# A change to a kernel

A Trainium2 kernel in raw Bass. Each change is traced through the code before it is run; then its result is given, and at the end why.

## The inputs

From the reference program:

~~~python
D_MODEL = 1024
BATCH = 1
SEQ = 256
DEPTH = 1
N_HEADS = 8
N_KV = 2
HEAD_DIM = 64
HPG = N_HEADS // N_KV
NSA_WIDTH = N_HEADS * HEAD_DIM
KV_WIDTH = N_KV * HEAD_DIM
ROPE_DIM = HEAD_DIM // 4
ROPE_THETA = 500000.0
CMP_BLOCK = 32
CMP_STRIDE = 16
SLC_BLOCK = 64
N_SLC = 16
WINDOW = 512
Q_BLOCK = 128
PHI_HIDDEN = 256
N_BRANCH = 3
LRU_WIDTH = D_MODEL
LRU_BLOCKS = 8
LRU_BD = LRU_WIDTH // LRU_BLOCKS
LRU_C = 8.0
CONV_W = 4
D_FF = 4 * D_MODEL
EPS = 1e-6
NEG = -1e30
FORCE_SCORE = 1e4
COL_WIDTHS = (NSA_WIDTH,) + (KV_WIDTH,) * 6 + (N_BRANCH * N_HEADS, LRU_WIDTH, LRU_WIDTH, 2 * D_MODEL)
IN_COLS = sum(COL_WIDTHS)
DEPTH_2 = 2
D_FF_2 = 2816
D_MIX = D_MODEL
N_KV_HEADS = 2
GROUP = N_HEADS // N_KV_HEADS
ATTN_W = N_HEADS * HEAD_DIM
KV_W = N_KV_HEADS * HEAD_DIM
CONV_CH = D_MIX - ATTN_W
CONV_WIDTH = 31
WINDOW_2 = 128
BLOCK = 128
ROT_DIM = HEAD_DIM // 4
PLE_DIM = 256
IN_W = ATTN_W + 2 * KV_W + 2 * CONV_CH
_drawn_inputs = setup_inputs
def setup_inputs(seed=0):
    out = dict(first_inputs(seed))
    for name, value in second_inputs(seed + 1).items():
        if name != "x":
            out[name + "_2"] = value
    return out
def setup_inputs(seed=0):
    import zlib
    import numpy as np
    out = dict(_drawn_inputs(seed))
    spreads = {}
    factors = {'norm1_w': 6.987,
     'q_norm_w': 8.0,
     'k_norm_w': 8.0,
     'phi_k_pos': 8.0,
     'phi_v_pos': 64.0,
     'conv_b': 3.979,
     'lru_ba': 22.187,
     'lru_bx': 8.0,
     'norm2_w': 3.159,
     'ffn1_norm_2': 8.0,
     'mix_norm_2': 3.561,
     'sinks_2': 44.008,
     'conv_ln_g_2': 37.936,
     'conv_ln_b_2': 43.544,
     'attn_out_norm_2': 46.048,
     'conv_out_norm_2': 48.432,
     'ffn2_norm_2': 8.0,
     'ple_norm_2': 59.728,
     'final_norm_2': 8.677,
     'conv_b_2': 8.0}
    for name, (base, spread) in spreads.items():
        noise = np.random.default_rng([zlib.crc32(name.encode()), seed]).standard_normal(out[name].shape)
        drawn = base * np.exp(spread * noise) if base else spread * noise
        out[name] = __import__('jax').numpy.asarray(drawn.astype(out[name].dtype))
    for name, factor in factors.items():
        out[name] = (out[name] * factor).astype(out[name].dtype)
    return out
~~~

## The kernel

This version passes the check below. Parts that the changes do not touch are left out, as marked.

~~~python
from contextlib import ExitStack
import numpy as np
import concourse.bass as bass
from concourse import mybir
F32 = mybir.dt.float32
F32R = mybir.dt.float32r
I32 = mybir.dt.int32
ALU = mybir.AluOpType
ACT = mybir.ActivationFunctionType
AX_X = mybir.AxisListType.X
P = 128
S = 256
TT = S // P
D = 1024
KD = D // P
COLS = 512
UNIT_K = 2
EPS = 1e-6
NEG = -1e30
HEADS, HD, KV = 8, 64, 2
# ... lines 21 to 24 left out
CMP_BLOCK, CMP_STRIDE = 32, 16
NCMP = (S - CMP_BLOCK) // CMP_STRIDE + 1
ROWS_C = KV * NCMP
KPHI = CMP_BLOCK * HD // P
PHI = 256
# ... lines 30 to 39 left out
KC = CONV // P
QUAD = P // KC
PHI_PART = P // QUAD
# ... lines 43 to 51 left out
STAGE, SPLIT = 8, 4
# ... lines 53 to 62 left out
class Count:
    def __init__(self, const, terms=()):
        self.const, self.terms = const, [t for t in terms if t[0] is not None and t[1]]
    def __add__(self, n):
        return Count(self.const + n, self.terms)
    def slot(self, n):
        assert all(c % n == 0 for _, c in self.terms)
        return self.const % n
    def lap(self, n):
        assert all(c % n == 0 for _, c in self.terms)
        return Count(self.const // n, [(r, c // n) for r, c in self.terms])
    def value(self, times=1):
        v = self.const * times
        for r, c in self.terms:
            v = r * (c * times) + v
        return v
def wait(eng, sem, count, times=1):
    v = count.value(times)
    if not isinstance(v, int) or v > 0:
        eng.wait_ge(sem, v)
class Plan:
# ... lines 84 to 92 left out
    def at(self, name, k=0, layer=None, step=None, per_step=0):
        n, looped = self.start[name]
        assert looped == (layer is not None), name
        return Count(n + k, [(layer, self.per_layer), (step, per_step)])
def units_of(k_tiles, per=UNIT_K):
    return k_tiles // per
U = units_of(KD)
# ... lines 100 to 110 left out
UNITS = Plan(_U1, _U2)
# ... lines 112 to 140 left out
class Chain:
    def __init__(self, eng, sem):
        self.eng, self.sem, self.n = eng, sem, 0
    def note(self, ins):
        self.n += 1
        ins.then_inc(self.sem, 1)
        return Count(self.n)
    def after(self, count):
        wait(self.eng, self.sem, count)
    def link(self, ins):
        self.after(self.note(ins))
# ... lines 152 to 181 left out
def build(nc, a, consts, out, layers=LAYERS):
    ctx = ExitStack()
    with ctx:
        def sb(name, shape, dt=F32, stack=ctx):
            return stack.enter_context(nc.sbuf_tensor(name, shape, dt))
        def sem(name):
            return ctx.enter_context(nc.semaphore(name))
# ... lines 189 to 209 left out
        at = SBUF_FIRST + free_at_start - nc.sbuf_bytes_remaining
        if at % LINE:
            sb("pad", [P, LINE - at % LINE], mybir.dt.uint8)
        stage = sb("stage", [P, STAGE, UNIT_K, COLS])
        w_hi = sb("w_hi", [P, SPLIT, UNIT_K, COLS], F32R)
        w_lo = sb("w_lo", [P, SPLIT, UNIT_K, COLS], F32R)
# ... lines 216 to 278 left out
        ysq = sm2[:, 0, :].rearrange("p (n s) -> p n s", n=KC)
# ... lines 280 to 284 left out
        mlp.close()
        g_hi = sb("g_hi", [P, KF2, S], F32R, stack=lay)
        g_lo = sb("g_lo", [P, KF2, S], F32R, stack=lay)
        hid2 = sb("hid2", [P, 2, TT, HALFW], stack=lay)
        silu = sb("silu", [P, 2, TT, HALFW], stack=lay)
        sig = sb("sig", [P, TT, COLS], stack=lay)
        pcur = sb("pcur", [P, TT, PLE], stack=lay)
        pl_hi = sb("pl_hi", [P, KPLE, S], F32R, stack=lay)
        pl_lo = sb("pl_lo", [P, KPLE, S], F32R, stack=lay)
        e_ple = sb("e_ple", [P, TT, D], stack=lay)
        gn = sb("gn", [P, D], stack=lay)
        u_t = sb("u_t", [P, 2 * KC, TAPS2 - 1 + S], stack=lay)
# ... lines 297 to 302 stand in the diff
        quad_ident = vec1[:, 0:QUAD]
        lay.close()
        merged, sq = xs, xs[:, :, 0:12 * HD]
        phi_w = [th[:, :, :], phi_own[:, :, :], p_t[:, 1, :].rearrange("p (k n) -> p k n", n=PHI)] + [
            xs[:, i, :].rearrange("p (k n) -> p k n", n=PHI) for i in range(2)]
        den2 = xs[:, :, :].rearrange("p t (f s) -> p (t f) s", s=S)
        acc = [ctx.enter_context(nc.psum_tensor(f"acc{i}", [P, TT, COLS], F32)) for i in range(2)]
        turns = ctx.enter_context(nc.psum_tensor("turns", [P, 2, 512], F32))
        turn = [turns[:, i, :] for i in range(2)]
        pair = ctx.enter_context(nc.psum_tensor("pair", [P, 2, 512], F32))
        score, outp = pair[:, 0, :], pair[:, 1, :]
        s_x = [sem(f"s_x{c}") for c in range(KD // UNIT_K)]
        s_blank = sem("s_blank")
        first_rows = [sem(f"first_rows{i}") for i in range(2)]
        s_ident = sem("s_ident")
        s_table = sem("s_table")
        s_norm = sem("s_norm")
        s_part_hi, s_part_lo = sem("s_part_hi"), sem("s_part_lo")
        s_const = sem("s_const")
        s_vecs2 = sem("s_vecs2")
        s_small = sem("s_small")
        s_raw = sem("s_raw")
        s_late = sem("s_late")
        s_zero = sem("s_zero")
        s_pcur = sem("s_pcur")
# ... lines 328 to 333 stand in the diff
        turn_hi = sem("turn_hi")
        turn_free = [sem(f"turn_free{i}") for i in range(2)]
        score_done, score_free = sem("score_done"), sem("score_free")
        out_done, out_free = sem("out_done"), sem("out_free")
        dve_chain = sem("dve_chain")
        s_squares = sem("s_squares")
        s_rstd = sem("s_rstd")
        s_sqattn = sem("s_sqattn")
        s_rattn = sem("s_rattn")
        s_qscale = sem("s_qscale")
        s_sums, s_roots = sem("s_sums"), sem("s_roots")
# ... lines 345 to 388 left out
        s_group_sum = sem("s_group_sum")
# ... lines 390 to 429 left out
        def evacuated(eng, name, layer=None):
            n = CHUNKS.at(name, 0, layer)
            wait(eng, acc_free[n.slot(2)], n.lap(2) + 1)
        def turn_read(eng, name, k, layer=None):
            n = TURNS.at(name, k, layer)
            wait(eng, turn_free[n.slot(2)], n.lap(2) + 1)
        def wide_sides(name, i, layer=None):
            d = CHUNKS.at(name, 0, layer).slot(2)
            return (acc[d], pair) if i % 2 == 0 else (acc[1 - d], turns)
        def wide_done(eng, name, i, layer=None, step=None):
            wait(eng, unit_used, UNITS.at(name, (i + 1) * U, layer, step, 2 * U))
# ... lines 441 to 444 left out
        def turns_read(eng, name, count, layer=None):
# ... lines 446 to 456 left out
        def _(sp):
            def load(name, source, layer=None, step=None, per_step=0, k=0, units=None):
                for i in units if units is not None else range(N_UNITS[name]):
                    n = UNITS.at(name, i + k, layer, step, per_step)
                    t = tiles_of(name)
                    src = source(i * t, t)
                    if n.const >= STAGE:
                        wait(sp, lo_done, n + (1 - STAGE))
                    sp.dma_start(stage[:, n.slot(STAGE), 0:t, 0:width(name)],
                                 src).then_inc(landed[n.slot(STAGE)], 16)
# ... lines 467 to 480 left out
            for i in range(U):
                x_quarter(i)
                if i < 2:
                    sp.dma_start(stage[:, i, 0:1, :], source(i * UNIT_K, 1)).then_inc(first_rows[i], 16)
                    sp.dma_start(stage[:, i, 1:2, :], source(i * UNIT_K + 1, 1)).then_inc(landed[i], 16)
# ... lines 486 to 544 left out
        def _(pool):
            pool.memset(blank, 0.0).then_inc(s_blank, 1)
            wait(pool, unit_used, Count(N_UNITS["ks"]))
# ... lines 548 to 563 left out
            wait(pool, s_rstd, RSTD.at("norm2", 1))
            for l in range(LAYERS):
                pool.dma_start(rawt[:, l, :], a["conv_w_2"][l].rearrange("j (r p) -> (j r) p", p=P)).then_inc(s_raw, 16)
            wait(pool, s_h, RESIDUAL.at("d", 3))
            p_rows = a["p_2"].rearrange("l o (t p) n -> p (l o t) n", p=P)
            for layer in range(layers):
                if layer:
                    wait(pool, turn_hi, HI_TURNS.at("Lp", 1, layer - 1))
                pool.dma_start(pcur[:, :, :], p_rows[:, layer * TT:(layer + 1) * TT, :]).then_inc(s_pcur, 16)
                if not layer:
                    pool.memset(u_t[:, :, :], 0.0).then_inc(s_zero, 1)
                    pool.memset(mean, 1.0 / CONV).then_inc(s_zero, 1)
# ... lines 576 to 581 stand in the diff
                pool.wait_ge(s_att_sums, 2 * layer + 1)
                pool.tensor_tensor(att_sums[:, 2 * S:3 * S], att_sums[:, 0:S], att_sums[:, S:2 * S],
                                   ALU.add).then_inc(s_att_sums, 1)
            pool.wait_ge(s_emb, layers)
            pool.dma_start(gn[:, :], a["final_norm_2"].partition_broadcast(P)).then_inc(s_late, 16)
            pool.wait_ge(s_late, 16 * (layers + 1))
            pool.wait_ge(s_zero, 3)
        @block.scalar
        def _(act):
            def split(name, layer=None, step=None, per_step=0, k=0, units=None):
                for i in units if units is not None else range(N_UNITS[name]):
                    n = UNITS.at(name, i + k, layer, step, per_step)
                    wait(act, landed[n.slot(STAGE)], n.lap(STAGE) + 1, 16)
                    if n.const >= SPLIT:
                        wait(act, unit_used, n + (1 - SPLIT))
                    t, w = tiles_of(name), width(name)
                    act.activation(w_hi[:, n.slot(SPLIT), 0:t, 0:w], stage[:, n.slot(STAGE), 0:t, 0:w],
                                   ACT.Copy).then_inc(hi_done, 1)
            def chunk_done(name, layer=None, step=None, k=0):
                wait(act, unit_used, UNITS.at(name, k * N_UNITS[name] + N_UNITS[name], layer, step, 2 * N_UNITS[name]))
# ... lines 602 to 615 left out
            def rows_scaled(dst, src, func, at="rstd"):
                for t in range(TT):
                    at_t = STATS[at] + t
                    ins = act.activation(dst(t), src(t), func, scale=stat[:, at_t:at_t + 1])
                return ins
            def rms_boundary(last, norm, dst, gain, first, residual, layer=None, done=0):
                n_last, a = N_UNITS[last], min(3, N_UNITS[last] // 2)
                split(last, layer, units=range(done, min(n_last, a + 3)))
                early = 1 if n_last < SPLIT else 0
# ... lines 625 to 682 left out
            def split_in_parts(i):
                n = UNITS.at("ks", i)
                for q, done in [(0, s_part_hi), (1, hi_done)]:
                    if q == 0:
                        act.wait_ge(first_rows[i], 16)
                    else:
                        wait(act, landed[n.slot(STAGE)], n.lap(STAGE) + 1, 16)
                    act.activation(w_hi[:, n.slot(SPLIT), q, :], stage[:, n.slot(STAGE), q, :],
# ... lines 691 to 802 left out
            act.activation(ghid[:, :], score, ACT.Copy).then_inc(score_free, 1)
# ... lines 804 to 936 left out
            def swiglu(f, after, layer, ahead=0):
# ... lines 938 to 973 left out
                after()
# ... lines 975 to 996 left out
            for layer in range(layers):
# ... lines 998 to 1032 left out
                n = TURNS.at("Latt1v", 0, layer)
                wait(act, turn_done, n + 1)
                act.activation(mixt2[:, 0:2, P:S], turn[n.slot(2)][:, 0:2 * P].rearrange("p (n q) -> p n q", q=P),
                               ACT.Copy).then_inc(turn_free[n.slot(2)], 1)
                split("Lca", layer, units=range(3, U))
                split("Lple0", layer)
                joint_exps_t("Latt", 2, 0, pt2, layer)
                b = chunk_done("Lcg", layer)
                rows_scaled(lambda t: sig[:, t, :], lambda t: acc[b][:, t, :], ACT.Sigmoid).then_inc(acc_free[b], 1)
                split("Lple1", layer)
                split("Lout_a0", layer, units=[0])
                act.wait_ge(s_zero, 3)
# ... lines 1045 to 1055 stand in the diff
                    for p in (2 * k, 2 * k + 1):
                        at = V2["attn"] + p
                        ins = act.activation(x_hi[:, p, :], mixt2[:, p, :], ACT.Copy, scale=vec2[:, layer, at:at + 1])
# ... lines 1059 to 1065 stand in the diff
                    pair_of = slice(2 * half, 2 * half + 2)
                    act.activation(ysq[:, pair_of, :], y[:, pair_of, :], ACT.Square).then_inc(s_ysq, 1)
                rows = stat[:, STATS["attn"]:STATS["attn"] + TT]
                n = TURNS.at("Lrows", 0, layer)
                wait(act, turn_done, n + 1)
                act.activation(rows, turn[n.slot(2)][:, 0:TT], ACT.Sqrt, bias=eps).then_inc(s_rattn, 1)
                split("Lout_c0", layer, units=[0])
                for half in range(2):
                    group_squares(half, s_centred, Count(half + 1, [(layer, 2)]))
                wait(act, score_done, SCORES.at("Lsum", 2, layer))
                act.activation(sig[:, 0, 0:S], score[:, 0:S], ACT.Sqrt, bias=eps).then_inc(score_free, 1)
                act.activation(warm(2), eps, ACT.Silu)
                split("Lout_c0", layer, units=[1])
                def silu_rows(n):
                    wait(act, s_yn, Count(n // 2 + 1, [(layer, 2)]))
                    act.activation(y[:, n, :], y[:, n, :], ACT.Silu, scale=vec2[:, layer, V2["ln_g"] + n:V2["ln_g"] + n + 1],
                                   bias=vec2[:, layer, V2["ln_b"] + n:V2["ln_b"] + n + 1]).then_inc(s_silu, 1)
                def rows_hi(n):
                    wait(act, s_silu, Count(n + 1, [(layer, KC)]))
# ... lines 1085 to 1093 left out
                group_squares(0, s_silu, Count(2, [(layer, KC)]))
                rows_hi(3)
                group_squares(1, s_silu, Count(4, [(layer, KC)]))
                split("Lout_c1", layer, units=[0])
                act.activation(warm(3), eps, ACT.Sqrt)
                wait(act, score_done, SCORES.at("Lsum", 3, layer))
                act.activation(stat[:, STATS["conv"]:STATS["conv"] + TT], score[:, 0:TT], ACT.Sqrt,
# ... lines 1101 to 1111 left out
                act.activation(sig[:, :, :], acc[b][:, :, :], ACT.Sigmoid).then_inc(s_sigs, 1)
# ... lines 1113 to 1125 left out
                if layer + 1 < layers:
                    b = chunk_done("Lgate1", layer)
                    for q in range(2):
                        cols = slice(q * HALFW, (q + 1) * HALFW)
                        act.activation(sig[:, :, cols], acc[b][:, :, cols], ACT.Sigmoid).then_inc(s_sigs, 1)
            b = CHUNKS.at("Lgate1", 0, layers - 1).slot(2)
            act.wait_ge(s_rows, 1)
            act.activation(sig[:, 0, :], acc[b][:, 0, :], ACT.Sigmoid).then_inc(s_sigs, 1)
# ... lines 1134 to 1136 left out
            act.activation(sig[:, 1, 0:HALFW], acc[b][:, 1, 0:HALFW], ACT.Sigmoid).then_inc(s_sigs, 1)
# ... lines 1138 to 1140 left out
            act.activation(sig[:, 1, HALFW:], acc[1 - b][:, 0, 0:HALFW], ACT.Sigmoid).then_inc(s_sigs, 1)
# ... lines 1142 to 1151 left out
        def _(dve):
            chain = Chain(dve, dve_chain)
            link, note, after = chain.link, chain.note, chain.after
            def split(name, layer=None, step=None, per_step=0, k=0, units=None):
                for i in units if units is not None else range(N_UNITS[name]):
                    n = UNITS.at(name, i + k, layer, step, per_step)
                    wait(dve, hi_done, n + 1)
                    t, w = tiles_of(name), width(name)
                    dve.tensor_tensor(w_lo[:, n.slot(SPLIT), 0:t, 0:w], stage[:, n.slot(STAGE), 0:t, 0:w],
                                      w_hi[:, n.slot(SPLIT), 0:t, 0:w].bitcast(F32), ALU.subtract).then_inc(lo_done, 1)
            def chunk_done(name, layer=None):
                wait(dve, unit_used, UNITS.at(name, N_UNITS[name], layer))
# ... lines 1164 to 1174 left out
            def rms_boundary(parts, norm, hi, lo, gain, first, layer=None, at=None, before=lambda: None, done=0):
# ... lines 1176 to 1181 left out
                early = 1 if n_last < SPLIT else 0
# ... lines 1183 to 1193 left out
            def turned_lo(hi, lo, name, k, gain=None, layer=None, step=None, per_step=0, at=None):
# ... lines 1195 to 1198 left out
                if gain is None:
                    dve.tensor_tensor(lo[:, bass.ds(at, 2), :], bank, hi[:, bass.ds(at, 2), :].bitcast(F32),
                                      ALU.subtract).then_inc(turn_free[n.slot(2)], 1)
                else:
                    for i in range(2):
                        ins = dve.scalar_tensor_tensor(lo[:, at + i, :], bank[:, i, :], gain[:, at + i:at + i + 1],
                                                       hi[:, at + i, :].bitcast(F32), ALU.mult, ALU.subtract)
# ... lines 1206 to 1210 left out
            def add_residual(name, c, scale, layer=None):
# ... lines 1212 to 1221 left out
                dve.sem_inc(s_h, 1)
            def rotate(x, table, tmp, x1_x2, between=lambda i: None):
                lo, hi = x1_x2
                dve.tensor_tensor(tmp[0], hi, table(2), ALU.mult)
                done = note(dve.tensor_tensor(tmp[1], lo, table(3), ALU.mult))
                between(0)
                after(done)
                dve.tensor_tensor(lo, lo, table(0), ALU.mult)
                done = note(dve.tensor_tensor(hi, hi, table(1), ALU.mult))
                between(1)
                after(done)
# ... lines 1233 to 1240 left out
            def joint_maxima(name, m, s, exps, mask, neg, layer=None, of_sink=None, halfway=lambda: None):
                heads_in, w = joint_heads(m)
                per = heads_in // 2
                wait(dve, score_done, SCORES.at(name, m + 1, layer))
# ... lines 1245 to 1258 left out
                if of_sink is None:
                    dve.sem_inc(s_negm, 1)
# ... lines 1261 to 1284 left out
            def mixed_in(name, m, mixed, layer=None):
                n = TURNS.at(f"{name}{m}v", 0, layer)
                wait(dve, turn_done, n + 1)
                if m == 0:
                    dst, src = mixed[:, :, 0:P], turn[n.slot(2)][:, :].rearrange("p (n q) -> p n q", q=P)
                else:
                    dst = mixed[:, 2 * (m - 1):2 * m, P:S]
                    src = turn[n.slot(2)][:, 0:2 * P].rearrange("p (n q) -> p n q", q=P)
                if name != "win":
                    ins = dve.tensor_copy(dst, src)
                else:
                    ins = dve.tensor_tensor(dst, dst, src, ALU.add)
                ins.then_inc(turn_free[n.slot(2)], 1)
            def vector_in(k, plan, done, free, bank, dst, cols):
# ... lines 1299 to 1301 left out
                dve.sem_inc(s_vec, 1)
            vector_in(0, SCORES, score_done, score_free, score, vec1[:, 0:KD], KD)
            gain = vec1[:, V1["norm1"]:V1["norm1"] + KD]
            def split_in_parts(i):
                n = UNITS.at("ks", i)
                dve.wait_ge(s_part_hi, i + 1)
                dve.tensor_tensor(w_lo[:, n.slot(SPLIT), 0, :], stage[:, n.slot(STAGE), 0, :],
                                  w_hi[:, n.slot(SPLIT), 0, :].bitcast(F32), ALU.subtract).then_inc(s_part_lo, 1)
                wait(dve, hi_done, n + 1)
                dve.tensor_tensor(w_lo[:, n.slot(SPLIT), 1, :], stage[:, n.slot(STAGE), 1, :],
                                  w_hi[:, n.slot(SPLIT), 1, :].bitcast(F32), ALU.subtract).then_inc(lo_done, 1)
# ... lines 1313 to 1321 left out
            vector_in(1, SCORES, score_done, score_free, score[:, KD:], vec1[:, KD:], NV1 - KD)
# ... lines 1323 to 1341 left out
            def zj_sum(i):
                turn_read(dve, "z", i)
                zi = z[:, 2 * i:2 * i + 2, :]
                src = bass.AP(zi.tensor, zi.offset, [zi.ap[0], [2, KPHI], [S, KV], [CMP_STRIDE, NCMP]])
                pos = vec1[:, V1["pos_" + "kv"[i]]:V1["pos_" + "kv"[i]] + KPHI]
                dve.tensor_tensor(zj[:, i, :, 0:ROWS_C].rearrange("p j (g n) -> p j g n", g=KV), src, pos.unsqueeze(2).unsqueeze(3).to_broadcast([P, KPHI, KV, NCMP]),
# ... lines 1348 to 1352 left out
            def conv_tap(j, i):
# ... lines 1354 to 1356 left out
                else:
                    after(tap_done[j - 1, i])
# ... lines 1359 to 1365 left out
                if j < TAPS1 - 1:
                    tap_done[j, i] = note(ins)
# ... lines 1368 to 1395 left out
            def lru_rest(k):
                dve.wait_ge(s_lruhi, k + 1)
                dve.tensor_tensor(lru_lo[:, 2 * k:2 * k + 2, :], xc[:, 2 * k:2 * k + 2, :],
                                  lru_hi[:, 2 * k:2 * k + 2, :].bitcast(F32), ALU.subtract).then_inc(s_lrulo, 1)
# ... lines 1400 to 1417 left out
            squared = note(dve.scalar_tensor_tensor(sq, qk_flat, 1.0 / HD, qk_flat, ALU.mult, ALU.mult))
            split("xr0", units=[3])
            after(squared)
# ... lines 1421 to 1427 left out
            scaled = note(dve.tensor_tensor(heads, heads, ss.unsqueeze(2).to_broadcast([P, TT * 12, HD]), ALU.mult))
            split("xr1", units=[1])
            after(scaled)
# ... lines 1431 to 1510 left out
            dve.tensor_tensor(pcf, pcf, pmx.unsqueeze(2).to_broadcast([P, TT * HEADS, NCMP]), ALU.subtract).then_inc(s_pcm, 1)
# ... lines 1512 to 1578 left out
            dve.sem_inc(s_mixo, 1)
            split("lru0", units=[3])
            for k in range(2):
                split("nsa0", units=[k])
                dve.wait_ge(s_nsahi, k + 1)
                dve.tensor_tensor(nsa_lo[:, 2 * k:2 * k + 2, :], mixt[:, 2 * k:2 * k + 2, :],
                                  nsa_hi[:, 2 * k:2 * k + 2, :].bitcast(F32), ALU.subtract).then_inc(s_nsalo, 1)
# ... lines 1586 to 1623 left out
            def ff_lo(i, step=None):
                wait(dve, s_hid_hi, HIDDEN.at("ff", i + 1, None, step, 2))
                at = 4 * i if step is None else step * 8 + 4 * i
                dve.tensor_tensor(f_lo[:, bass.ds(at, 4), :], hid1[:, i % 2, :, :].rearrange("p t (n s) -> p (t n) s", s=S),
                                  f_hi[:, bass.ds(at, 4), :].bitcast(F32), ALU.subtract).then_inc(s_hid_lo, 1)
# ... lines 1629 to 1649 left out
            wait(dve, score_done, SCORES.at("taps", 1))
            by_quad = score[:, 0:LAYERS * P].rearrange("p (l j i k h) -> p l j i k h", l=LAYERS, i=2, k=2, h=2)
# ... lines 1652 to 1657 left out
            by_row = score[:, 0:LAYERS * P].rearrange("p (l r) -> p l r", l=LAYERS)
# ... lines 1659 to 1669 left out
            link(dve.tensor_scalar(a1, a1, 1.5 * 2 ** 23, None, ALU.subtract))
# ... lines 1671 to 1681 left out
            def swiglu(f, layer, between=lambda i: None, ahead=0):
# ... lines 1683 to 1698 left out
                def hid_lo(i, step=None):
                    wait(dve, s_hid_hi, HIDDEN.at(f"L{f}_hid", i + 1, layer, step, 2))
                    at = 2 * i if step is None else step * 4 + 2 * i
                    dve.tensor_tensor(g_lo[:, bass.ds(at, 2), :], hid2[:, i % 2, :, :],
                                      g_hi[:, bass.ds(at, 2), :].bitcast(F32), ALU.subtract).then_inc(s_hid_lo, 1)
                half_r = note(dve.tensor_scalar(ffn, stat[:, 0:TT], 0.5, None, ALU.mult))
# ... lines 1705 to 1724 left out
                dve.sem_inc(acc_free[CHUNKS.at(f"L{f}_up0", 0, layer).slot(2)], 1)
                after(half_r)
# ... lines 1727 to 1740 left out
            dve.sem_inc(acc_free[b], 1)
            for layer in range(layers):
# ... lines 1743 to 1748 left out
                def diagonals(i):
                    if i == U:
                        wait(dve, unit_used, UNITS.at(f"La_up{UPS - 1}", U, layer))
# ... lines 1752 to 1770 left out
                wait(dve, s_krows, Count(1, [(layer, 1)]))
                rotate_heads(HEADS, HEADS + KV, rope2, qk2, ropet2).then_inc(s_qk, 1)
                wait(dve, s_qk, Count(3, [(layer, 2)]))
# ... lines 1774 to 1790 left out
                for t in range(TT):
                    ins = dve.tensor_scalar(sig[:, t, :], sig[:, t, :], stat[:, t:t + 1], None, ALU.mult)
                link(ins)
                b = chunk_done("Lca", layer)
                dve.tensor_tensor(u[:, :, :], acc[b][:, :, :], sig[:, :, :], ALU.mult).then_inc(acc_free[b], 1)
# ... lines 1796 to 1799 left out
                dve.sem_inc(s_mixo, 1)
                dve.wait_ge(s_zero, 3)
                def shifted_half(k):
# ... lines 1803 to 1807 left out
                    wait(dve, s_shifted, Count(k + 1, [(layer, 2)]))
                    dve.sem_inc(s_in_place, 1)
                def late_taps(half):
# ... lines 1811 to 1823 left out
                            link(ins)
                    ins.then_inc(s_late_taps, 1)
                    wait(dve, s_late_taps, Count(half + 1, [(layer, 2)]))
                    dve.sem_inc(turn_free[TURNS.at("Lu", half, layer).slot(2)], 1)
                for half in range(2):
                    shifted_half(half)
                    late_taps(half)
                split("Lout_a0", layer)
                for k in range(2):
                    wait(dve, s_mixhi, Count(k + 1, [(layer, 2)]))
                    for p in (2 * k, 2 * k + 1):
                        at = V2["attn"] + p
# ... lines 1836 to 1854 stand in the diff
                attn_factors = note(dve.reciprocal(stat[:, at:at + TT], stat[:, at:at + TT]))
                wait(dve, score_done, SCORES.at("Lsum", 1, layer))
                over = [P, 2, S]
                for half in range(2):
                    yh = y[:, 2 * half:2 * half + 2, :]
                    dve.scalar_tensor_tensor(yh, score[:, 0:S].unsqueeze(1).to_broadcast(over), -1.0, yh,
                                             ALU.mult, ALU.add).then_inc(s_centred, 1)
                wait(dve, s_centred, Count(2, [(layer, 2)]))
# ... lines 1863 to 1869 stand in the diff
                wait(dve, score_free, SCORES.at("Lsum", 2, layer))
                link(dve.reciprocal(rs, rs))
                for half in range(2):
                    yh = y[:, 2 * half:2 * half + 2, :]
                    dve.tensor_tensor(yh, yh, rs.unsqueeze(1).to_broadcast(over), ALU.mult).then_inc(s_yn, 1)
                split("Lout_c0", layer, units=[0])
                for n in range(KC):
                    wait(dve, s_convhi, Count(n + 1, [(layer, KC)]))
                    dve.scalar_tensor_tensor(x_lo[:, 4 + n, :], y[:, n, :], vec2[:, layer, V2["conv"] + n:V2["conv"] + n + 1],
                                             x_hi[:, 4 + n, :].bitcast(F32), ALU.mult, ALU.subtract).then_inc(s_convlo, 1)
                    if n == 1:
# ... lines 1881 to 1887 stand in the diff
                    wait(dve, score_free, SCORES.at("Lsum", 3, layer))
                    link(dve.reciprocal(stat[:, at:at + TT], stat[:, at:at + TT]))
                rms_boundary(["Lout_c0", "Lout_c1"], "Lb_norm", x2_hi, x2_lo, vec2[:, layer, V2["ffn2"]:V2["ffn2"] + KD], "Lb_up0",
                             layer, "conv", conv_factors)
                at, e = STATS["ple"], STATS["e"]
                wait(dve, s_ple, Count(4, [(layer, 4)]))
                rooted(dve.tensor_tensor(stat[:, e:e + TT], stat[:, at:at + TT], stat[:, at + TT:at + 2 * TT], ALU.add),
                       "Lple", layer)
                link(dve.reciprocal(stat[:, e:e + TT], stat[:, e:e + TT]))
                def embedding_normed(i):
                    if i in (U, U + 3):
# ... lines 1899 to 1923 left out
                def gated_residual(cols, k, rows=slice(0, TT)):
                    wait(dve, s_sigs, Count(k + 1, [(layer, 3)]))
                    here = slice(cols.start % COLS, cols.start % COLS + cols.stop - cols.start)
                    link(dve.tensor_tensor(sig[:, rows, here], sig[:, rows, here], e_ple[:, rows, cols], ALU.mult))
                    dve.tensor_tensor(h[:, rows, cols], h[:, rows, cols], sig[:, rows, here], ALU.add).then_inc(s_h, 1)
# ... lines 1929 to 1936 left out
                dve.sem_inc(acc_free[CHUNKS.at("Lgate0", 0, layer).slot(2)], 1)
# ... lines 1938 to 1947 left out
                if layer + 1 < layers:
# ... lines 1949 to 1951 left out
                    dve.sem_inc(acc_free[CHUNKS.at("Lgate1", 0, layer).slot(2)], 1)
# ... lines 1953 to 1980 left out
        def _(pe):
            def chunk(name, hi, lo, layer=None, step=None, k=0, ready=lambda kt: None, bank=None,
# ... lines 1983 to 1988 left out
                for i in range(N_UNITS[name]) if units is None else units:
                    n = UNITS.at(name, i + k * N_UNITS[name], layer, step, 2 * N_UNITS[name])
                    for q in range(tiles):
                        kt = i * tiles + q
                        ready(kt)
                        if q == 0:
                            wait(pe, lo_done, n + 1)
                        wh, wl = w_hi[:, n.slot(SPLIT), q, 0:w], w_lo[:, n.slot(SPLIT), q, 0:w]
                        for t in range(TT if bank is None else 1):
# ... lines 1998 to 2004 left out
                            mm = pe.matmul(dst, xl, wh, start=False, stop=kt == last)
                    mm.then_inc(unit_used, 1)
            def turned(name, k, pieces, layer=None, step=None, per_step=0):
# ... lines 2008 to 2011 left out
                for src in pieces:
                    rows_in, cols_in = src.shape
                    mm = pe.transpose(turn[n.slot(2)][0:cols_in, at:at + rows_in], src, ident[0:rows_in, 0:rows_in])
                    at += rows_in
                mm.then_inc(turn_done, 1)
            def pieces(src, k):
                return [src[:, t, f * P:(f + 1) * P] for f in (2 * k, 2 * k + 1) for t in range(TT)]
            def turn_rows(name, src, count, layer=None):
                for k in range(count):
                    turned(name, k, pieces(src, k), layer)
            def free(plan, sem_free, name, k, layer=None):
                wait(pe, sem_free, plan.at(name, k, layer))
            def joint_scores(name, m, q, keys, kbase, layer=None):
# ... lines 2025 to 2027 left out
                for k in range(per):
                    g, a = (k // 2, k % 2) if m == 0 else (m - 1, k)
                    for i in range(2):
                        half = slice(i * HD, (i + 1) * HD)
                        mm = pe.matmul(pair[:, i, k * w:(k + 1) * w], q[half, 2 * g + a, t * P:(t + 1) * P],
                                       keys[half, kbase + g, 0:w], start=k == 0, stop=k == per - 1)
                mm.then_inc(score_done, 1)
# ... lines 2035 to 2038 left out
            def joint_values(name, m, s, probs, v, layer=None):
# ... lines 2040 to 2042 left out
                for x in range(2):
                    g = x if m == 0 else m - 1
                    for i in range(2):
                        by_tile = probs[:, s, i * COLS:(i + 1) * COLS].rearrange("p (a x q) -> p a x q", a=2, x=2)
                        src = by_tile[:, x, :, :] if m == 0 else by_tile[:, :, x, :]
                        at = x * 2 * P if m == 0 else 0
                        mm = pe.matmul(turn[n.slot(2)][i * HD:(i + 1) * HD, at:at + 2 * P], v(0 if m == 0 else x, g), src,
                                       start=m == 0 or x == 0, stop=m == 0 or x == 1)
                mm.then_inc(turn_done, 1)
# ... lines 2052 to 2059 left out
            pe.transpose(score[:, 0:KD], raw1[0:KD, :], ident[0:KD, 0:KD]).then_inc(score_done, 1)
# ... lines 2061 to 2064 left out
            def first_unit(i):
                n, c = UNITS.at("ks", i), CHUNKS.at("ks").slot(2)
                def product(q, t, rows, weights, start=False, stop=False):
                    return pe.matmul(acc[c][:, t, :], rows[:, i * UNIT_K + q, t * P:(t + 1) * P],
                                     weights[:, n.slot(SPLIT), q, :], start=start, stop=stop)
                wait(pe, turn_hi, HI_TURNS.at("norm1", i + 1))
                for q in range(UNIT_K):
                    if q == 0 and i < 2:
                        pe.wait_ge(s_part_hi, i + 1)
                    else:
                        wait(pe, hi_done, n + 1)
                    for t in range(TT):
                        product(q, t, x_hi, w_hi, start=i == 0 and q == 0)
                    if q == 0:
                        turn_read(pe, "norm1", i)
                    for t in range(TT):
                        product(q, t, x_lo, w_hi)
# ... lines 2082 to 2084 left out
                for q in range(UNIT_K):
                    if q == 0 and i < 2:
                        pe.wait_ge(s_part_lo, i + 1)
                    else:
                        wait(pe, lo_done, n + 1)
                    for t in range(TT):
                        mm = product(q, t, x_hi, w_lo, stop=i + 1 == U and q + 1 == UNIT_K)
                mm.then_inc(unit_used, 1)
            def vectors_in(kt):
                if kt == UNIT_K:
                    pe.wait_ge(score_free, 1)
                    pe.wait_ge(s_const, 16 * 8)
                    pe.transpose(score[:, 0:NV1], raw1[:, :], ident[0:NV1, 0:NV1]).then_inc(score_done, 1)
# ... lines 2098 to 2106 left out
            def phi_round(r):
                i, part = divmod(r, PHI_ROUNDS // 2)
                pe.wait_ge(phi_landed[r % len(phi_w)], 16 * (r // len(phi_w) + 1))
                for g in range(PHI_PART):
                    mm = pe.matmul(score[g * QUAD:(g + 1) * QUAD, i * PHI:(i + 1) * PHI], zj[:, i, part * PHI_PART + g, :],
                                   phi_w[r % len(phi_w)][:, g, :], start=part == 0, stop=part == PHI_ROUNDS // 2 - 1)
                mm.then_inc(s_phi_used, 1)
# ... lines 2114 to 2119 left out
            def lru_gate(which, k):
                bank = next_turn(*GATE_TURN[which, k])
                pe.wait_ge(s_xc, k // 2 + 1)
                for m in range(2):
                    f = 2 * k + m
                    mm = pe.matmul(bank[:, m * S:(m + 1) * S], w_gates[:, 0 if which == "r" else 1, f, :], xc[:, f, :],
                                   start=True, stop=True)
                mm.then_inc(turn_done, 1)
# ... lines 2128 to 2159 left out
            pe.sem_inc(score_done, 1)
# ... lines 2161 to 2166 left out
            for i in range(4):
                mm = pe.matmul(bank[:, i * QUAD:(i + 1) * QUAD], ghid[:, i * P:(i + 1) * P], ct[:, C_FOLD:C_FOLD + QUAD],
                               start=True, stop=True)
            mm.then_inc(turn_done, 1)
# ... lines 2171 to 2174 left out
            for i in range(2):
                for m in range(2):
                    mm = pe.matmul(bank[0:ROWS_C, i * HD:(i + 1) * HD], ghid_t[:, 2 * i + m, :], w_phi2[:, i, m, :],
                                   start=m == 0, stop=m == 1)
            mm.then_inc(turn_done, 1)
# ... lines 2180 to 2196 left out
            for t in range(TT):
                for p in range(PAIRS):
                    at = t * HEADS * NCMP + p * 2 * NCMP
                    mm = pe.matmul(bank[:, at:at + 2 * NCMP], q_t[:, p, t * P:(t + 1) * P],
                                   kb[:, p // KV, :, :].rearrange("p i n -> p (i n)"), start=True, stop=True)
            mm.then_inc(turn_done, 1)
# ... lines 2203 to 2227 left out
            for k in range(2):
                bank = next_turn("cmp", k)
                for i in range(2):
                    mm = pe.matmul(bank[:, i * S:(i + 1) * S], vb[:, 4 * k + 2 * i:4 * k + 2 * i + 2, :].rearrange("p h d -> p (h d)"),
                                   pc_t[:, :], start=True, stop=True)
                mm.then_inc(turn_done, 1)
# ... lines 2234 to 2292 left out
            def wide_chunk(name, i, hidden, chunk_slot, others_free, layer=None, step=None, ready=lambda kt: None,
# ... lines 2294 to 2303 left out
                for first in range(0, U, 2):
                    both = [(unit, UNITS.at(name, i * U + unit, layer, step, 2 * U)) for unit in (first, first + 1)]
                    products = ([(q, m) for q in range(UNIT_K) for m in range(4)] if i == 0 else
                                [(q, m) for m in order for q in range(UNIT_K)])
                    for unit, n in both:
                        for q, m in products:
# ... lines 2310 to 2312 left out
                            if (q, m) == products[0]:
                                wait(pe, hi_done, n + 1)
                            if i == 1 and step is None and unit == 0 and q == 0 and m >= 2:
                                others_free(m)
                            pe.matmul(banks[m], w_hi[:, n.slot(SPLIT), q, m * P:(m + 1) * P], x2[:, kt, :],
                                      start=kt == 0, stop=False)
                    for unit, n in both:
                        wait(pe, lo_done, n + 1)
                        for q, m in products:
                            kt = unit * UNIT_K + q
                            mm = pe.matmul(banks[m][:, S:], w_lo[:, n.slot(SPLIT), q, m * P:(m + 1) * P],
                                           x2[:, kt, 0:S], start=False, stop=kt == KD - 1)
                        mm.then_inc(unit_used, 1)
# ... lines 2326 to 2337 left out
            def last_ff(kt):
                if kt == 0:
                    wait(pe, s_hid_lo, HIDDEN.at("ff", NF - 1))
                elif kt == 5 * UNIT_K:
# ... lines 2342 to 2344 left out
                    for l in range(LAYERS):
                        mm = pe.matmul(score[:, l * P:(l + 1) * P], rawt[:, l, :], ident[0:rows_t, :], start=True, stop=True)
                    mm.then_inc(score_done, 1)
# ... lines 2348 to 2368 left out
            def swiglu(f, layer, first=lambda kt: None, last=lambda kt: None):
# ... lines 2370 to 2382 left out
                wait(pe, s_r_rows, Count(2 * layer + 1 + int(f == "b")))
# ... lines 2384 to 2399 left out
            for layer in range(layers):
# ... lines 2401 to 2403 left out
                def embedding_in(kt):
                    mix_rest(kt)
                    if kt == KD - UNIT_K:
                        wait(pe, s_pcur, Count(1, [(layer, 1)]), 16)
                        turned("Lp", 0, pieces(pcur, 0), layer)
                chunk("Lq", x_hi, x_lo, layer, ready=embedding_in)
                def conv_round(half, weights, src, first, last):
                    for c in range(KC):
                        for k in range(2):
                            rows_in, n = slice(2 * k * QUAD, 2 * (k + 1) * QUAD), half * KC + c
                            mm = pe.matmul(pair[c * QUAD:(c + 1) * QUAD, k, half * S:(half + 1) * S], weights(rows_in, n),
                                           src(rows_in, n), start=first, stop=last)
                    return mm
                def conv():
                    for half in range(2):
                        wait(pe, s_in_place, Count(half + 1, [(layer, 2)]))
                        for j in range(PAIRS_PE):
                            mm = conv_round(half, lambda rows_in, n: diag[rows_in, n, j, :],
                                            lambda rows_in, n: u_t[rows_in, n, 2 * j:2 * j + S], j == 0, j == PAIRS_PE - 1)
                    mm.then_inc(s_conv, 1)
                def values_of_layer(s, g):
                    return vv2[:, s, g * HD:(g + 1) * HD]
                def beside_gate(kt):
                    if kt == 1:
                        wait(pe, s_kd, Count(2, [(layer, 1)]))
# ... lines 2429 to 2448 left out
                wait(pe, s_qk, Count(2, [(layer, 2)]))
# ... lines 2450 to 2452 left out
                joint_values("Latt", 2, 0, pt2, values_of_layer, layer)
                turn_read(pe, "Lp", 0, layer)
                def conv_in_turn(half):
                    evacuated(pe, "Lca", layer)
                    turned("Lu", half, [u[:, t, f * P:(f + 1) * P] for f in (half, 2 + half) for t in range(TT)], layer)
                chunk("Lple0", pl_hi, pl_lo, layer, ready=lambda kt: conv_in_turn(0) if kt == 1 else None)
                conv_in_turn(1)
                chunk("Lple1", pl_hi, pl_lo, layer)
                wait(pe, s_mixo, Count(2, [(layer, 1)]))
                wait(pe, s_diag, Count(1, [(layer, 1)]))
                free(SCORES, score_free, "Lsum", 0, layer)
# ... lines 2464 to 2473 stand in the diff
                    if kt == 0:
                        wait(pe, s_att_sums, Count(2, [(layer, 2)]))
                        bank = next_turn("Lrows", 0, layer)
                        for t in range(TT):
                            mm = pe.matmul(bank[:, t:t + 1], att_sums[:, 2 * S + t * P:2 * S + (t + 1) * P], mean[:, 0:1],
                                           start=True, stop=True)
                        mm.then_inc(turn_done, 1)
                    elif kt == 2:
                        feature_means(0)
                chunk("Lout_a0", x_hi, x_lo, layer, ready=squares_mean)
                chunk("Lout_a1", x_hi, x_lo, layer, ready=lambda kt: feature_means(1) if kt == 0 else None)
# ... lines 2485 to 2496 stand in the diff
                swiglu("b", layer, second_half("Lb_norm", "Lout_c", layer),
                       first_half("Lraw", "Lb_dn", "Lb_dn1", layer))
                chunk("Lgate0", x_hi, x_lo, layer, ready=second_half("Lraw", "Lb_dn", layer))
                if layer + 1 < layers:
                    chunk("Lgate1", x_hi, x_lo, layer, ready=lambda kt: norm_first(
                        kt, KD // 2, RESIDUAL.at("Lgate", 1, layer), layer + 1))
            c = CHUNKS.at("Lgate1", 0, layers - 1)
            wait(pe, acc_free[c.slot(2)], c.lap(2))
            def last_rows(bank, t, cols):
                for kt in range(KD):
                    n = UNITS.at("Lgate1", kt // UNIT_K, layers - 1)
                    wait(pe, lo_done, n + 1)
                    wh, wl = (w[:, n.slot(SPLIT), kt % UNIT_K, cols] for w in (w_hi, w_lo))
# ... lines 2510 to 2512 left out
                    mm = pe.matmul(bank, xl, wh, start=False, stop=kt == KD - 1)
                mm.then_inc(s_rows, 1)
# ... lines 2515 to 2533 left out
~~~

## The check

Each version is built for the chip and then run in the instruction-level simulator with its race detector on. The run must end, and the outputs must be finite and agree with the reference within bounds. A version can fail by a data race, a semaphore race, a deadlock, NaN or inf, wrong values, a read of memory that it has not written, or a refusal by the build. The simulator fills memory that was never written with NaN and refuses most reads of bytes that still belong to an earlier tile. The race detector takes semaphore waits and drains, with what follows from them, as order. Queue order serves between TensorE's matmuls and transposes, except in the row-tile case below; on another engine it does not order a compute instruction's write after an earlier compute instruction's read, whatever the distance. It also counts as data races, when nothing orders them, two engines on one PSUM bank and 32-partition quadrant, reads included; two matmuls from different row tiles of one tiling mode into one bank and quadrant; and two Pool instructions in which different Q7 cores both read or both write the same 16 partitions, the cores being counted from each operand's start partition. A wait on an engine's compute instruction covers its earlier compute instructions. Most reads of SBUF or PSUM bytes last written under another tensor's name are refused, padding included.

## Change 1, to the kernel above

~~~diff
--- before.py
+++ after.py
@@ -297,6 +297,7 @@
         r_rows = sb("r_rows", [P, TT, P], stack=lay)
         r_cols = sb("r_cols", [P, S], stack=lay)
         group_sums = sig[:, 1, :].rearrange("p (n s) -> p n s", n=2)
+        all_sums = sig[:, 0, S:2 * S]
         mean = masks[:, 0, 0:P]
         blank = xs[:, 0, 0:P]
         att_sq, att_sums = xs[:, 0, :], xs[:, 1, 0:3 * S]
@@ -328,6 +329,7 @@
         landed = [sem(f"landed{i}") for i in range(STAGE)]
         hi_done = sem("hi_done")
         lo_done = sem("lo_done")
+        s_pool_lo = sem("s_pool_lo")
         unit_used = sem("unit_used")
         acc_free = [sem(f"acc_free{i}") for i in range(2)]
         turn_done = sem("turn_done")
@@ -576,6 +578,11 @@
                 else:
                     pool.wait_ge(s_emb, layer)
                 pool.dma_start(gn[:, :], a["ple_norm_2"][layer].partition_broadcast(P)).then_inc(s_late, 16)
+                for i in range(2):
+                    n = UNITS.at("Lout_a1", i, layer)
+                    wait(pool, hi_done, n + 1)
+                    pool.tensor_tensor(w_lo[:, n.slot(SPLIT), :, :], stage[:, n.slot(STAGE), :, :],
+                                       w_hi[:, n.slot(SPLIT), :, :].bitcast(F32), ALU.subtract).then_inc(s_pool_lo, 1)
                 pool.wait_ge(s_sqattn, layer + 1)
                 pool.tensor_tensor(att_sums[:, 0:2 * S], att_sq[:, 0:2 * S], att_sq[:, 2 * S:4 * S],
                                    ALU.add).then_inc(s_att_sums, 1)
@@ -1045,11 +1052,13 @@
                 for k in range(2):
                     if k == 1:
                         split("Lout_a0", layer, units=[1])
+                        split("Lout_a1", layer, units=[0])
                     n = TURNS.at("Lu", k, layer)
                     wait(act, turn_done, n + 1)
                     for copy_to, copy_from in shifted_pairs(k, range(KC // 2), turn[n.slot(2)]):
                         ins = act.activation(copy_to, copy_from, ACT.Copy)
                     ins.then_inc(s_shifted, 1)
+                split("Lout_a1", layer, units=[1])
                 wait(act, s_mixo, Count(2, [(layer, 1)]))
                 act.activation(att_sq, mixt2[:, :, :].rearrange("p n q -> p (n q)"), ACT.Square).then_inc(s_sqattn, 1)
                 for k in range(2):
@@ -1059,7 +1068,6 @@
                     ins.then_inc(s_mixhi, 1)
                 for c in range(2):
                     embedding_out(c)
-                split("Lout_a1", layer)
                 embedding_squares(0)
                 def group_squares(half, ready, count):
                     wait(act, ready, count)
@@ -1836,19 +1844,23 @@
                         ins = dve.scalar_tensor_tensor(x_lo[:, p, :], mixt2[:, p, :], vec2[:, layer, at:at + 1],
                                                        x_hi[:, p, :].bitcast(F32), ALU.mult, ALU.subtract)
                     ins.then_inc(s_mixlo, 1)
-                split("Lout_a1", layer, units=range(1))
+                wait(dve, s_pool_lo, Count(2, [(layer, 2)]))
+                for i in range(2):
+                    dve.sem_inc(lo_done, 1)
                 wait(dve, s_conv, Count(1, [(layer, 1)]))
                 for k in range(2):
                     of = slice(2 * k, 2 * k + 2)
                     dve.tensor_tensor(y[:, of, :], pair[:, k, :].rearrange("p (n s) -> p n s", s=S), y_late[:, of, :],
                                       ALU.add).then_inc(s_yin, 1)
                 def sum_groups(src, half):
-                    dve.tensor_tensor(group_sums[:, half, :], src[:, 2 * half, :], src[:, 2 * half + 1, :],
-                                      ALU.add).then_inc(s_group_sum, 1)
+                    return note(dve.tensor_tensor(group_sums[:, half, :], src[:, 2 * half, :], src[:, 2 * half + 1, :],
+                                                  ALU.add))
+                def sum_halves(summed):
+                    after(summed)
+                    dve.tensor_tensor(all_sums, group_sums[:, 0, :], group_sums[:, 1, :], ALU.add).then_inc(s_group_sum, 1)
                 wait(dve, s_yin, Count(2, [(layer, 2)]))
-                for half in range(2):
-                    sum_groups(y, half)
-                split("Lout_a1", layer, units=range(1, 2))
+                summed = note(dve.tensor_tensor(group_sums[:, :, :], y[:, 0:2, :], y[:, 2:4, :], ALU.add))
+                sum_halves(summed)
                 at = STATS["attn"]
                 wait(dve, s_rattn, Count(1, [(layer, 1)]))
                 dve.sem_inc(turn_free[TURNS.at("Lrows", 0, layer).slot(2)], 1)
@@ -1863,7 +1875,8 @@
                 dve.sem_inc(score_free, 1)
                 for half in range(2):
                     wait(dve, s_ysq, Count(half + 1, [(layer, 4)]))
-                    sum_groups(ysq, half)
+                    summed = sum_groups(ysq, half)
+                sum_halves(summed)
                 after(attn_factors)
                 add_residual("Lout_a0", 0, stat[:, at:at + TT], layer)
                 rs = sig[:, 0, 0:S]
@@ -1881,7 +1894,8 @@
                         split("Lout_c0", layer, units=[1])
                 for half in range(2):
                     wait(dve, s_ysq, Count(2 + half + 1, [(layer, 4)]))
-                    sum_groups(ysq, half)
+                    summed = sum_groups(ysq, half)
+                sum_halves(summed)
                 add_residual("Lout_a1", 1, stat[:, at:at + TT], layer)
                 def conv_factors():
                     at = STATS["conv"]
@@ -2464,10 +2478,8 @@
                 conv()
                 def feature_means(i):
                     free(SCORES, score_free, "Lsum", i, layer)
-                    for half in range(2):
-                        wait(pe, s_group_sum, Count(2 * i + half + 1, [(layer, 6)]))
-                        mm = pe.matmul(score[:, 0:S], mean, group_sums[:, half, :], start=half == 0, stop=half == 1)
-                    mm.then_inc(score_done, 1)
+                    wait(pe, s_group_sum, Count(i + 1, [(layer, 3)]))
+                    pe.matmul(score[:, 0:S], mean, all_sums, start=True, stop=True).then_inc(score_done, 1)
                 pe.wait_ge(s_zero, 3)
                 wait(pe, s_mixlo, Count(2, [(layer, 2)]))
                 def squares_mean(kt):
@@ -2485,12 +2497,11 @@
                 def row_means(kt):
                     wait(pe, s_convlo, Count(kt + 1, [(layer, KC)]))
                     if kt == 3:
-                        wait(pe, s_group_sum, Count(6, [(layer, 6)]))
+                        wait(pe, s_group_sum, Count(3, [(layer, 3)]))
                         free(SCORES, score_free, "Lsum", 2, layer)
                         for t in range(TT):
-                            for half in range(2):
-                                mm = pe.matmul(score[:, t:t + 1], group_sums[:, half, t * P:(t + 1) * P], mean[:, 0:1],
-                                               start=half == 0, stop=half == 1)
+                            mm = pe.matmul(score[:, t:t + 1], all_sums[:, t * P:(t + 1) * P], mean[:, 0:1],
+                                           start=True, stop=True)
                         mm.then_inc(score_done, 1)
                 chunk("Lout_c0", x_hi[:, 4:, :], x_lo[:, 4:, :], layer, ready=row_means)
                 chunk("Lout_c1", x_hi[:, 4:, :], x_lo[:, 4:, :], layer, ready=first_half("Lb_norm", "Lout_c", "Lout_c1", layer))
~~~

### Trace

1. The diff, hunk by hunk.
- H1: new view `all_sums = sig[:, 0, S:2*S]`, columns 256..511 of `sig` row 0, shape [128, 256].
- H2: new semaphore `s_pool_lo`.
- H3: Pool computes `w_lo` for both `Lout_a1` units, waiting on `hi_done`, incrementing `s_pool_lo`; reads `stage`, `w_hi`; writes `w_lo` (F32R).
- H4, H5: ACT's `split("Lout_a1")` moves earlier: unit 0 inside `k == 1`, unit 1 before the `s_mixo` wait.
- H6: DVE's two `Lout_a1` splits go; `wait s_pool_lo` plus two `sem_inc(lo_done)`; new `sum_halves` writes `all_sums`; the first sum is regrouped.
- H7, H8: `sum_halves` after the `ysq` sums.
- H9, H10: PE waits on `s_group_sum` rescaled from 6 to 3 per layer; one matmul from `all_sums` into `score`.

2. Legality of the Pool instruction. All three operands are SBUF, start at partition 0 and span 128 partitions, so each Q7 core keeps its own 16. The output `w_lo` is F32R. The Trainium skill does not say whether GpSimd may write float32r, so no verdict rests on it. `stage[:, slot, :, :]` is [128, 2, 512]; `tiles_of` and `width` are left out, while two units of four feature tiles fit 2 tiles per unit.

3. Deadlock from the early ACT split? Let `Lout_a0` start at unit a0; with two units each, `Lout_a1` holds a0+2 and a0+3, provided the plan (left out) follows PE's chunk order. PE order: `Lple0`, `Lple1`, `Lout_a0`, `Lout_a1`. With PLE 256 each `Lple` chunk is two units of one tile: a0-4 and a0-3, then a0-2 and a0-1. ACT's split waits `unit_used >= n + (1 - SPLIT)` = n-3.
- Unit a0+2 needs count a0-1, meaning `Lple0` and the first unit of `Lple1` have finished. It sits before the `k == 1` turn wait. PE's `Lple0` and the first unit of `Lple1` need `conv_in_turn(0)`, `conv_in_turn(1)` and the earlier splits, and nothing from ACT after this point.
- Unit a0+3 needs count a0, meaning `Lple1` has finished. `Lple1` follows `conv_in_turn(1)` and precedes the `s_mixo`, `s_diag`, `conv()` waits. Its `lo_done` comes from a DVE split placed in left-out lines before `Lout_a0`. No cycle is visible.
- `landed` for a0+3 needs `lo_done >= n-7`, which is long met.

4. Pool ordering. Pool waits `hi_done >= n+1`. That increment follows ACT's `landed` wait (stage data present) and `unit_used >= n-3` (PE finished reading the old `w_lo` slot), so the write to `w_lo` is ordered behind both. Pool's next wait, `s_sqattn`, comes from ACT's Square, which now follows both splits. Pool reaches H3 after `s_emb >= layer` or the layer-0 memsets; `s_zero` increments precede it.

5. `lo_done` counting. DVE waits `s_pool_lo >= 2` (layer 0) and `>= 4` (layer 1), matching two increments per layer. The two `sem_inc` would be a fault if they could overtake `Lout_a0`'s attached increments: the Trainium skill, page "PSUM — Partial Sum Buffer", states that a sequencer instruction does not wait for earlier engine instructions to complete. PE waits `lo_done >= a0+2` for unit a0+1. If both bare increments landed first, PE would pass too early. Between them stand `wait(dve, s_mixhi...)`, four `scalar_tensor_tensor`, and the wait on `s_pool_lo`. None of these waits is on a DVE instruction. `s_pool_lo` follows `hi_done` from ACT, whose printed waits do not follow DVE's `Lout_a0` split. `s_mixhi` follows `s_mixo`, issued on DVE before the split. So no printed wait orders the attached increments for a0 and a0+1 before the two `sem_inc`.

6. Comparison with the other bare increments. `wait(dve, s_late_taps...)` precedes `sem_inc(turn_free)`, `wait(dve, s_centred...)` precedes `sem_inc(score_free)`, and `wait(dve, s_shifted)` precedes `sem_inc(s_in_place)`: each first waits for what it announces. The new pair announces a count including DVE's own two earlier subtracts, with no wait on `lo_done` or `s_mixlo`. PE itself does `wait(pe, s_mixlo, Count(2...))` before `chunk("Lout_a0")`, which covers DVE's earlier instructions, so PE's waits for a0+1 and a0+2 are met with the data really written. SP waits `lo_done >= n-7` with no such cover: for unit a0+8, SP waits a0+1 and then overwrites the `stage` slot of unit a0. Either DVE's subtract for a0 or a bare `sem_inc` can meet that wait. In the second case the DMA would overwrite a slot that the subtract still reads. On the engine, the queue depth of 8 with two subtracts and four later instructions does not force completion before the sequencer moves on. This is a wait that different increments can meet: a semaphore race. In the likely timing, Pool's slow subtracts may finish later, but nothing orders it.

7. `all_sums` and `sig`. Earlier, `sig[:, :, :]` is read by DVE's `u` product. The first `sum_halves` follows `after(summed)`, a chain wait on a later DVE instruction, which covers that read. `rs = sig[:, 0, 0:S]` is disjoint from columns 256..511. The name stays `sig`.

8. Rewrites of `all_sums` after PE reads it.
- Second write: DVE has passed `wait(score_done, Lsum 1)`, incremented by the matmul that read it.
- Third write: DVE has passed `score_free` at Lsum 2, from ACT's Sqrt after `score_done` Lsum 2.
- `Lgate0` sigmoid into `sig` follows later `unit_used` counts from PE.
- `group_sums` rewrites follow `wait(s_centred)` and `link(reciprocal(rs))`, which cover `sum_halves`' reads.

9. The removed split of unit 1 took away only a `hi_done` wait. The centring writes to `y` follow the `y` read, which `after(summed)` covers. `chain.n` simply grows in unrolled Python loops.

10. Values. y0+y2 plus y1+y3 is the total of the four groups, as is (0+1)+(2+3) for `ysq`. `s_group_sum` runs 1, 2, 3 in layer 0 and 4, 5, 6 in layer 1, matching `Count(i + 1, [(layer, 3)])` and `Count(3, ...)`. In `row_means` the second `start=True` clears bits only, and column 0 keeps its data.

11. Forecast. Data paths, counts and the deadlock check close. The open fault is step 6: two unguarded `dve.sem_inc(lo_done, 1)` unordered with DVE's attached `lo_done` increments for `Lout_a0`, seen by SP's wait. The F32R output on Pool is an unsettled risk at build. The semaphore race on `lo_done` is expected first.

Verdict before the run: it fails with a semaphore race (chance of passing: 35 in 100).

### Result

The version failed with a semaphore race.

~~~text
SemaphoreRace: SP (I-528) waits for semaphore $128 lo_done >= 215, which can be met by DVE (I-4473) (incremented it to 215) and also by DVE (I-4483) (incremented it to 217): on hardware the wait may pass after either.
~~~

## Trying a fix

Step 6 found it: SP's wait for `lo_done >= 215` counts DVE's I-4473, likely the first `Lout_a0` subtract; I-4483, reaching 217, is likely the first bare `sem_inc`. DVE must wait for its own subtracts first; a wait placed there mends both increments for every reader.

~~~diff
--- before.py
+++ after.py
@@ -1845,4 +1845,5 @@
                                                        x_hi[:, p, :].bitcast(F32), ALU.mult, ALU.subtract)
                     ins.then_inc(s_mixlo, 1)
+                wait(dve, lo_done, UNITS.at("Lout_a1", 0, layer))
                 wait(dve, s_pool_lo, Count(2, [(layer, 2)]))
                 for i in range(2):
~~~

The count before `Lout_a1` covers both `Lout_a0` subtracts, so each bare increment follows every attached one that SP or PE counts. DVE issued those subtracts earlier, and their inputs do not depend on this wait, so no cycle arises. Remaining risks are the order of the two adjacent bare increments and a hidden fault around `all_sums`, whose printed reads and rewrites are ordered. Passing is likely. Chance of passing: 85 in 100.

The patched version passed the check.

The run confirms that the added wait cures the fault: the bare increments now follow DVE's `Lout_a0` subtracts. That the awaited count takes in both subtracts rests on the left-out lines that build `UNITS`; the counts 215 and 217 in the message fit it. The patched version was not run on a chip. The added wait also holds back whatever DVE issues after it until those subtracts are done; Pool's work and `all_sums` stay. The forecast's "every attached one that SP or PE counts" is too wide: the `Lout_c0` subtracts come later. No other printed line adds to `lo_done` bare.

## Why change 1 failed

For a wait on a count, an increment that the wait did not count is safe when it is ordered after the wait, or after the increments that the wait counted. The bare pair was ordered after neither SP's wait nor DVE's `Lout_a0` subtracts, which rests on the Trainium skill, page "PSUM — Partial Sum Buffer": a sequencer instruction waits for earlier instructions to be dispatched, not completed. Before the change, every printed `lo_done` increment rode on its own subtract.

On a chip, an early pass would let SP's DMA overwrite a `stage` slot that the subtract still reads. Whether chip timing ever reaches that order is not run.

The trace in hindsight. Step 5 found the missing order, and step 6 named the waiter that it harms. One sentence of step 5 does not hold: PE would not pass too early, because, as step 6 itself says, PE's `wait(pe, s_mixlo, Count(2, ...))` already covers both subtracts. Step 3 rested on left-out lines (plan order, `Lple` unit counts, DVE's `Lple1` split), and step 2 on left-out `tiles_of` and `width`. The patched version keeps Pool's F32R write to `w_lo`, which settles that doubt for the build and simulator, not for the chip. It also keeps the early ACT splits and `all_sums`, so the conclusions of steps 3, 4 and 7 to 10 hold under the check.

To carry over. When work that incremented a counting semaphore moves to another engine and a bare `sem_inc` stands in for it, check it against each wait that does not count it: it must be ordered after that wait, or after the increments that the wait counted, the same engine's attached ones included, unless an earlier wait of the waiter already covers those increments. Test every waiter of the count, the DMA queue that refills the staging slots included.
